# Gated convolution and attention mixer followed by a routed 64-expert layer

A Trainium2 kernel in Tile, and a series of changes to it. Each change is traced through the code, then its result is given.

The kernel normalises 512 tokens held in `xt`, and projects them in `units`, each a closure that `run_units` calls in order. `run_units` calls `stage` for a unit's weights up to one weight-bearing unit ahead; `stage` loads them by DMA and splits them into `wh` and `wl`, so that products of split operands keep accuracy on TensorE. Pools of tagged tiles give each tag a fixed number of slots, a tile takes its slot at its first write, and the dependencies traced from the code order engines and DMAs. The mixer runs rotary attention over 8 heads with convolution units as fillers, then merges both through gates into `xt`. The second part routes each token to two of 64 experts, gathers and scatters tokens by matmul, and handles crowded experts in a dynamic loop.

## The inputs

The reference program's inputs, by name, type and shape:

~~~text
x: float32 [1, 512, 1024]
norm1_g: float32 [1, 1024]
w_in: float32 [1, 1024, 6656]
conv_w: float32 [1, 3, 1024]
q_norm_g: float32 [1, 128]
k_norm_g: float32 [1, 128]
w_conv_out: float32 [1, 1024, 1024]
w_attn_out: float32 [1, 1024, 1024]
w_o: float32 [1, 1024, 1024]
norm2_g: float32 [1, 1024]
w_group: float32 [1, 1024, 8]
w_router: float32 [1, 1024, 64]
w1: float32 [1, 64, 1024, 512]
w3: float32 [1, 64, 1024, 512]
w2: float32 [1, 64, 512, 1024]
~~~

## The kernel

This version passes the check below.

~~~python
from contextlib import ExitStack
import numpy as np
import concourse.bass as bass
import concourse.tile as tile
from concourse import mybir
from concourse.masks import make_identity
from concourse._compat import with_exitstack
F32 = mybir.dt.float32
F32R = mybir.dt.float32r
BF16 = mybir.dt.bfloat16
I32 = mybir.dt.int32
AF = mybir.ActivationFunctionType
OP = mybir.AluOpType
AX = mybir.AxisListType.X
PSUM = bass.MemoryType.PSUM
P = 128
T = 512
NT = T // P
D = 1024
NK = D // P
HD = 128
NH = 8
NKV = 2
EPS = 1e-6
NE = 64
NG = 8
FE = 512
CAP = 32
LOADS = (0, 1, 2, 4, 5)
CUTS = (0, 256, 512, 768, 1024)
OVB = 128
C_CB, C_CC, C_CX, C_Q, C_K, C_V, C_GC, C_GA = 0, 1024, 2048, 3072, 4096, 4352, 4608, 5632
@with_exitstack
def block_kernel(ctx, tc, x, norm1_g, w_in, conv_w, q_norm_g, k_norm_g, w_conv_out,
                 w_attn_out, w_o, norm2_g, w_group, w_router, w1, w3, w2, rope, out):
    nc = tc.nc
    V, A, G, TE = nc.vector, nc.scalar, nc.gpsimd, nc.tensor
    x = x[0]
    out = out[0]
    w_in, w_conv_out, w_attn_out, w_o = w_in[0], w_conv_out[0], w_attn_out[0], w_o[0]
    w1, w3, w2 = w1[0], w3[0], w2[0]
    cst = ctx.enter_context(tc.tile_pool(name="cst", bufs=1))
    big = ctx.enter_context(tc.tile_pool(name="big", bufs=1))
    ps = ctx.enter_context(tc.tile_pool(name="ps", bufs=1, space=PSUM))
    def slot(i, shape, dt, name):
        return big.tile(shape, dt, tag=f"s{i}", name=name)
    def octet(i, dt, name):
        whole = slot(i, [P, NK, T], dt, name)
        return lambda k: whole[:, k, :]
    def bank(i, name):
        return ps.tile([P, 512], F32, tag=f"b{i}", name=name)
    def ring(ids):
        n = [0]
        def take(name):
            n[0] += 1
            return bank(ids[(n[0] - 1) % len(ids)], name)
        return take
    pa, psx, pt = ring((0, 1, 2, 3)), ring((4, 5)), ring((6, 7))
    def mm(o, l, r, start, stop):
        return TE.matmul(o, l, r, start=start, stop=stop)
    xt = cst.tile([P, NT, D], F32, name="xt")
    def load_x(t):
        nc.sync.dma_start(xt[:, t, :], x[t * P:(t + 1) * P, :])
    load_x(0)
    load_x(1)
    g1 = cst.tile([P, NK], F32, name="g1")
    A.dma_start(g1, norm1_g[0].rearrange("(k p) -> p k", p=P), allow_slow_non_contiguous=True)
    identr = cst.tile([P, P], F32R, name="identr")
    ident = identr.bitcast(F32)
    ones = cst.tile([P, 1], F32, name="ones")
    V.memset(ones, 1.0)
    nhalf = cst.tile([P, NT], F32, name="nhalf")
    V.memset(nhalf, -0.5)
    warm = cst.tile([P, 1], F32, name="warm")
    g2 = cst.tile([P, NK], F32, name="g2")
    g2j = cst.tile([P, NK], F32, name="g2j")
    cw = cst.tile([P, 3, NK], F32, name="cw")
    wr = cst.tile([P, NK, NG + NE], F32, name="wr")
    gp = {nm: cst.tile([P, 2], F32, name=f"gp{nm}") for nm in "kq"}
    def load_constants():
        for nm, src in (("k", k_norm_g), ("q", q_norm_g)):
            g = src[0].rearrange("(i two) -> two i", two=2)
            for h in range(2):
                for j in range(2):
                    nc.sync.dma_start(gp[nm][h * 64:(h + 1) * 64, j:j + 1], g[(h + j) % 2, :, None],
                                      allow_slow_non_contiguous=True)
        nc.sync.dma_start(cw, conv_w[0].rearrange("w (k p) -> p w k", p=P), allow_slow_non_contiguous=True)
        nc.sync.dma_start(g2, norm2_g[0].rearrange("(k p) -> p k", p=P), allow_slow_non_contiguous=True)
        nc.sync.dma_start(g2j, norm2_g[0].rearrange("(p j) -> p j", j=NK))
        nc.sync.dma_start(wr[:, :, 0:NG], w_group[0].rearrange("(k p) e -> p k e", p=P))
        nc.sync.dma_start(wr[:, :, NG:], w_router[0].rearrange("(k p) e -> p k e", p=P))
        G.tensor_tensor(wr, wr, g2[:, :, None].to_broadcast([P, NK, NG + NE]), op=OP.mult)
    mixer = ExitStack()
    pools = {}
    def open_pool(stack, nm):
        pools[nm] = stack.enter_context(tc.tile_pool(name=nm, bufs=1))
    open_pool(mixer, "wk")
    open_pool(mixer, "st")
    def wtile(name, tag="w", bufs=4, shape=None, dt=F32):
        return pools["wk"].tile(shape or [P, T], dt, tag=tag, name=name, bufs=bufs)
    rp = wtile("rp", "rp", 1, [P, 2, T])
    eye = wtile("eye")[:, :P]
    with tc.high_priority():
        make_identity(nc, eye)
        V.tensor_copy(identr, eye)
    late_x = [lambda: (load_x(2), load_x(3)), lambda: None]
    iog = cst.tile([P, NG], F32, name="iog")
    G.iota(iog, pattern=[[1, NG]], base=-NG, channel_multiplier=0, allow_small_or_imprecise_dtypes=True)
    io32 = cst.tile([P, CAP], F32, name="io32")
    G.iota(io32, pattern=[[1, CAP]], base=0, channel_multiplier=0, allow_small_or_imprecise_dtypes=True)
    iorow = wtile("iorow")[:, :P]
    G.iota(iorow, pattern=[[1, P]], base=0, channel_multiplier=-1, allow_small_or_imprecise_dtypes=True)
    tri = cst.tile([P, P], BF16, name="tri")
    V.tensor_scalar(tri, iorow, 0.0, None, op0=OP.is_gt)
    onesb = cst.tile([P, 1], BF16, name="onesb")
    V.memset(onesb, 1.0)
    def stage(src, perm=False):
        shape = [P, src.shape[1], src.shape[2]]
        raw = pools["st"].tile(shape, F32, tag="raw", name="raw", bufs=2)
        nc.sync.dma_start(raw, src)
        if late_x:
            late_x.pop()()
        wh = pools["st"].tile(shape, F32R, tag="wh", name="wh", bufs=2)
        wl = pools["st"].tile(shape, F32R, tag="wl", name="wl", bufs=2)
        r, h, l = raw, wh, wl
        if perm:
            r = r.rearrange("p k (i two) -> p k two i", two=2)
            h = h.rearrange("p k (two i) -> p k two i", two=2)
            l = l.rearrange("p k (two i) -> p k two i", two=2)
        A.copy(h, r)
        V.tensor_tensor(l, r, h.bitcast(F32), op=OP.subtract)
        return wh, wl
    def cols(w, c0, n=P, k0=0, k1=NK, perm=False):
        return w.rearrange("(k p) c -> p k c", p=P)[:, k0:k1, c0:c0 + n], perm
    def proj(o, wt, m):
        wh, wl = wt
        for k in range(NK):
            mh, ml = m(k)
            mm(o, wh[:, k, :], mh, k == 0, False)
            mm(o, wh[:, k, :], ml, False, False)
            mm(o, wl[:, k, :], mh, False, k == NK - 1)
    def split(h, l, full):
        A.copy(h, full)
        V.tensor_tensor(l, full, h.bitcast(F32), op=OP.subtract)
    units = []
    def unit(fn, src=None):
        units.append((fn, src))
    def run_units(ahead=1):
        todo = [i for i, (_, src) in enumerate(units) if src is not None]
        ready = {}
        for i, (fn, src) in enumerate(units):
            while todo and (todo[0] <= i or len([j for j in ready if j > i]) < ahead):
                j = todo.pop(0)
                ready[j] = stage(*units[j][1])
            if src is None:
                fn()
            else:
                fn(ready.pop(i))
        units.clear()
    uH, uL = (slot(i, [P, NK, T], F32R, f"u{i}") for i in (0, 1))
    def u(k):
        return uH[:, k, :], uL[:, k, :]
    ss = cst.tile([P, NT], F32, name="ss")
    var = cst.tile([P, NT], F32, name="var")
    rstd = cst.tile([P, NT], F32, name="rstd")
    diags = {}
    def norm_stat(t):
        c = slice(t, t + 1)
        sq = wtile("sq", "q", 1, [P, D])
        A.activation(sq, xt[:, t, :], AF.Square, accum_out=ss[:, c])
        V.tensor_scalar(var[:, c], ss[:, c], 1.0 / D, EPS, op0=OP.mult, op1=OP.add)
        G.tensor_tensor(rstd[:, c], var[:, c], nhalf[:, c], op=OP.pow)
    def norm_diag(t):
        diags[t] = wtile("diag", "z", 1, [P, 4, P])[:, 0, :]
        V.tensor_scalar(diags[t], ident, rstd[:, t:t + 1], None, op0=OP.mult)
    def norm_in(t):
        dg = diags.pop(t)
        for b in range(2):
            tp = pt("tpu")
            tpv = tp.rearrange("p (k c) -> p k c", k=4)
            for k in range(4):
                mm(tpv[:, k, :], xt[:, t, (4 * b + k) * P:(4 * b + k + 1) * P], dg, True, True)
            f = wtile("f")
            fv = f.rearrange("p (k c) -> p k c", k=4)
            V.tensor_tensor(fv, tpv, g1[:, 4 * b:4 * b + 4, None].to_broadcast([P, 4, P]), op=OP.mult)
            h = uH[:, 4 * b:4 * b + 4, t * P:(t + 1) * P]
            l = uL[:, 4 * b:4 * b + 4, t * P:(t + 1) * P]
            A.copy(h, fv)
            (G if b else V).tensor_tensor(l, fv, h.bitcast(F32), op=OP.subtract)
    rk = slot(6, [P, 4, T], F32, "rk")
    def rope_tables_in():
        nc.sync.dma_start(rk[:, 2:4, :], rope.rearrange("a p t -> p a t"))
        load_constants()
        for nm, dst in (("k", rk), ("q", rp)):
            for j in range(2):
                V.tensor_scalar(dst[:, j, :], rk[:, 2 + j, :], gp[nm][:, j:j + 1], None, op0=OP.mult)
    def rope_apply(o, tab):
        xw = wtile("xw")
        A.copy(xw[64:128, :], o[0:64, :])
        A.copy(xw[0:64, :], o[64:128, :])
        sq = wtile("sq")
        A.activation(sq, o, AF.Square)
        f = wtile("f")
        V.tensor_tensor(f, o, tab[:, 0, :], op=OP.mult)
        G.tensor_tensor(xw, xw, tab[:, 1, :], op=OP.mult)
        V.tensor_tensor(f, f, xw, op=OP.add)
        return f, sq
    def norm_rstd(sq):
        st_ps = pt("st_ps")
        for t in range(NT):
            mm(st_ps[:, t:t + 1], sq[:, t * P:(t + 1) * P], ones[:, 0:1], True, True)
        r = wtile("r", "r", 2, [P, 3, NT])
        V.tensor_scalar(r[:, 0, :], st_ps[:, 0:NT], 1.0 / HD, EPS, op0=OP.mult, op1=OP.add)
        G.tensor_tensor(r[:, 1, :], r[:, 0, :], nhalf, op=OP.pow)
        return r
    kv = slot(2, [P, 4, 1024], F32R, "kv")
    kH, kL, vH, vL = (kv[:, i, :] for i in range(4))
    vacc = []
    def v_unit(half):
        def f(wt):
            if half == 0:
                vacc.extend(pa("o_v") for _ in range(NT))
            for t in range(NT):
                if half == 0:
                    if t + 2 < NT:
                        norm_stat(t + 2)
                    norm_in(t)
                    if t + 2 < NT:
                        norm_diag(t + 2)
                o = vacc[t]
                c = slice(t * P, (t + 1) * P)
                for k in range(4):
                    kk = 4 * half + k
                    mh, ml = u(kk)
                    mm(o[:, :256], mh[:, c], wt[0][:, k, :], kk == 0, False)
                    mm(o[:, :256], ml[:, c], wt[0][:, k, :], False, False)
                    mm(o[:, :256], mh[:, c], wt[1][:, k, :], False, kk == NK - 1)
                if half == 1:
                    split(vH[:, t * 256:(t + 1) * 256], vL[:, t * 256:(t + 1) * 256], o[:, :256])
            if half == 0:
                rope_tables_in()
        unit(f, cols(w_in, C_V, 256, 4 * half, 4 * half + 4))
    kpart = {}
    def k_unit(g):
        def f(wt):
            o = pa("o_k")
            proj(o, wt, u)
            kpart[g] = rope_apply(o, rk)
        unit(f, cols(w_in, C_K + g * HD, perm=True))
    def k_norm_unit(g):
        def f():
            fk, sq = kpart.pop(g)
            r = norm_rstd(sq)
            bc = pt("bc")
            for t in range(NT):
                mm(bc[:, t * P:(t + 1) * P], r[:, 1, t:t + 1].to_broadcast([P, P]), ident, True, True)
            V.tensor_tensor(fk, fk, bc, op=OP.mult)
            split(kH[:, g * T:(g + 1) * T], kL[:, g * T:(g + 1) * T], fk)
        unit(f)
    OH, OL = octet(3, F32R, "OH"), octet(4, F32R, "OL")
    heads = {}
    def q_unit(h):
        def f(wt):
            o = pa("o_q")
            proj(o, wt, u)
            fq, sq = rope_apply(o, rp)
            q = wtile("q", "q", 1, [P, 2, T], F32R)
            split(q[:, 0], q[:, 1], fq)
            heads[h] = (q, sq)
        unit(f, cols(w_in, C_Q + h * HD, perm=True))
    def rstd_unit(h):
        def f():
            q, sq = heads.pop(h)
            r = norm_rstd(sq)
            V.tensor_scalar(r[:, 2, :], r[:, 1, :], -float(HD) ** -0.5, None, op0=OP.mult)
            V.tensor_scalar(r[:, 1, :], r[:, 1, :], float(HD) ** -0.5, None, op0=OP.mult)
            heads[h] = (q, r, [])
        unit(f)
    def score(h, t):
        q, r, ps_ = heads[h]
        kc = slice((h // 4) * T, (h // 4 + 1) * T)
        c = slice(t * P, (t + 1) * P)
        s = pa("s")
        mm(s, q[:, 0, c], kH[:, kc], True, False)
        mm(s, q[:, 0, c], kL[:, kc], False, False)
        mm(s, q[:, 1, c], kH[:, kc], False, True)
        m = wtile("m", "m", 8, [P, 4])
        V.reduce_max(m[:, 0:1], s, axis=AX)
        V.tensor_scalar(m[:, 1:2], m[:, 0:1], r[:, 2, t:t + 1], None, op0=OP.mult)
        if not soft:
            soft.append(slot(5, [P, 2, NT, T], F32, "p"))
        p = soft[0][:, h % 2, t, :]
        A.activation(p, s, AF.Exp, bias=m[:, 1:2], scale=r[:, 1, t:t + 1], accum_out=m[:, 2:3])
        V.reciprocal(m[:, 3:4], m[:, 2:3])
        V.tensor_scalar(p, p, m[:, 3:4], None, op0=OP.mult)
        ps_.append(p)
    pps, soft = {}, []
    def turn(h, t):
        if t == 0:
            pps[h] = slot(6, [P, 2, NT, T], F32R, "pp")
        p = heads[h][2][t]
        c = slice(t * P, (t + 1) * P)
        tp = (psx if t % 2 else pt)("tp_p")
        tpv = tp.rearrange("p (k c) -> p k c", k=4)
        for k in range(4):
            TE.transpose(tpv[:, k, :], p[:, k * P:(k + 1) * P], ident)
        hi = pps[h][:, 0, :, c]
        A.copy(hi, tpv)
        V.tensor_tensor(pps[h][:, 1, :, c], tpv, hi.bitcast(F32), op=OP.subtract)
    def turn_score_unit(h, half):
        def f():
            for t in (2 * half, 2 * half + 1):
                if h >= 0:
                    turn(h, t)
                if h + 1 < NH:
                    score(h + 1, t)
        unit(f)
    def pv_unit(h):
        g = h // 4
        def f():
            heads.pop(h)
            pp = pps.pop(h)
            o = pa("o_pv")
            for k in range(4):
                vc = slice(k * 256 + g * HD, k * 256 + (g + 1) * HD)
                mm(o, vH[:, vc], pp[:, 0, k, :], k == 0, False)
                mm(o, vH[:, vc], pp[:, 1, k, :], False, False)
                mm(o, vL[:, vc], pp[:, 0, k, :], False, k == 3)
            split(OH(h), OL(h), o)
        unit(f)
    cbH, cbL = octet(7, F32R, "cbH"), octet(8, F32R, "cbL")
    conv = {}
    def cbz(k):
        return cbH(k), cbL(k)
    def cc_unit(k):
        def f(wt):
            o = pa("o_cc")
            proj(o, wt, u)
            conv[k] = wtile("cc", "z", 1)
            A.copy(conv[k], o)
        unit(f, cols(w_in, C_CC + k * P))
    def cx_unit(k):
        def f(wt):
            o = pa("o_cx")
            proj(o, wt, u)
            m, z = wtile("mz"), conv[k]
            V.tensor_tensor(m, o, z, op=OP.mult)
            V.tensor_scalar(z, m, cw[:, 1, k:k + 1], None, op0=OP.mult)
            V.scalar_tensor_tensor(z[:, 1:T], m[:, 0:T - 1], cw[:, 0, k:k + 1], z[:, 1:T], op0=OP.mult, op1=OP.add)
            V.scalar_tensor_tensor(z[:, 0:T - 1], m[:, 1:T], cw[:, 2, k:k + 1], z[:, 0:T - 1],
                                   op0=OP.mult, op1=OP.add)
        unit(f, cols(w_in, C_CX + k * P))
    def cb_unit(k):
        def f(wt):
            o = pa("o_cb")
            proj(o, wt, u)
            fz = wtile("f")
            V.tensor_tensor(fz, o, conv.pop(k), op=OP.mult)
            split(*cbz(k), fz)
        unit(f, cols(w_in, C_CB + k * P))
    fillers = [(fn, k) for k in range(NK) for fn in (cc_unit, cx_unit, cb_unit)]
    def fill(n=1):
        for _ in range(n):
            if fillers:
                fn, k = fillers.pop(0)
                fn(k)
    for t in range(2):
        with tc.high_priority():
            norm_stat(t)
            norm_diag(t)
    v_unit(0)
    v_unit(1)
    k_unit(0)
    k_unit(1)
    k_norm_unit(0)
    fill()
    k_norm_unit(1)
    for h in range(-1, NH):
        if h + 1 < NH:
            q_unit(h + 1)
            fill()
            rstd_unit(h + 1)
        turn_score_unit(h, 0)
        fill()
        turn_score_unit(h, 1)
        if h >= 0:
            fill()
            pv_unit(h)
    gates = {}
    def gate_unit(nm, i, c0, k):
        def f(wt):
            o = pa("o_g")
            proj(o, wt, u)
            if nm not in gates:
                gates[nm] = octet(i, F32, nm)
            A.activation(gates[nm](k), o, AF.Sigmoid)
        unit(f, cols(w_in, c0 + k * P))
    def yc_unit(k):
        def f(wt):
            o = pa("o_yc")
            proj(o, wt, cbz)
            g = gates["gc"](k)
            V.tensor_tensor(g, o, g, op=OP.mult)
        unit(f, cols(w_conv_out, k * P))
    merged = []
    def m_of(k):
        return merged[k // 4][:, 0, k % 4, :], merged[k // 4][:, 1, k % 4, :]
    def ya_unit(k):
        def f(wt):
            o = pa("o_ya")
            proj(o, wt, lambda j: (OH(j), OL(j)))
            if not merged:
                merged.extend(slot(7 + i, [P, 2, 4, T], F32R, f"m{i}") for i in range(2))
            fm = wtile("f")
            V.tensor_tensor(fm, o, gates["ga"](k), op=OP.mult)
            G.tensor_tensor(fm, fm, gates["gc"](k), op=OP.add)
            split(*m_of(k), fm)
        unit(f, cols(w_attn_out, k * P))
    ss2 = cst.tile([P, 2, NT], F32, name="ss2")
    NL = NG + NE
    lps = []
    oacc = []
    oh = {}
    def o_mm(t, n, kk):
        wh, wl = oh[kk]
        mh, ml = m_of(kk)
        c = slice(t * P, (t + 1) * P)
        nsl = slice(n * 512, (n + 1) * 512)
        o = oacc[2 * t + n]
        mm(o, mh[:, c], wh[:, 0, nsl], kk == 0, False)
        mm(o, ml[:, c], wh[:, 0, nsl], False, False)
        mm(o, mh[:, c], wl[:, 0, nsl], False, kk == NK - 1)
    tb = ring((1, 2, 3))
    def x1_add(t, n):
        nsl = slice(n * 512, (n + 1) * 512)
        V.tensor_tensor(xt[:, t, nsl], oacc[2 * t + n], xt[:, t, nsl], op=OP.add)
    def x1_sumsq(t, n):
        A.activation(wtile("sq1"), xt[:, t, n * 512:(n + 1) * 512], AF.Square, accum_out=ss2[:, n, t:t + 1])
    def logits(t, n):
        tp = tb("tp_x")
        tpv = tp.rearrange("p (k c) -> p k c", k=4)
        for k in range(4):
            TE.transpose(tpv[:, k, :], xt[:, t, n * 512 + k * P:n * 512 + (k + 1) * P], ident)
        xT = wtile("xT", "w")
        xTv = xT.rearrange("p (k c) -> p k c", k=4)
        A.copy(xTv, tpv)
        if not lps:
            lps.append(bank(0, "lps"))
        for k in range(4):
            mm(lps[0][:, t * NL:(t + 1) * NL], xTv[:, k, :], wr[:, 4 * n + k, :], n == 0 and k == 0, n == 1 and k == 3)
    def o_unit(kk):
        def f(wt):
            oh[kk] = wt
            if kk == 0:
                oacc.extend(bank(i, "o_o") for i in range(8))
            if kk < NK - 2:
                for t in range(NT):
                    for n in range(2):
                        o_mm(t, n, kk)
            elif kk == NK - 1:
                A.activation(warm, gates["ga"](NK - 1)[:, 0:1], AF.Exp)
                def last(t, n):
                    for j in (NK - 2, NK - 1):
                        o_mm(t, n, j)
                    x1_add(t, n)
                def logits_of(t):
                    for n in range(2):
                        logits(t, n)
                        x1_sumsq(t, n)
                last(0, 0), last(0, 1)
                last(1, 0), last(1, 1)
                logits_of(0)
                last(2, 0), last(2, 1)
                logits_of(1)
                last(3, 0)
                logits_of(2)
                last(3, 1)
                logits(3, 0)
                logits(3, 1)
                x1_sumsq(3, 0)
                x1_sumsq(3, 1)
        unit(f, (w_o.rearrange("(k p) c -> p k c", p=P)[:, kk:kk + 1, :], False))
    order = [5, 0, 1, 3, 4, 2, 6, 7, 8]
    names = ("w1", "w3", "w2")
    wtiles = {}
    def weight_tile(i):
        shape = [P, 4, D] if i % 3 == 2 else [P, NK, FE]
        nm = f"{names[i % 3]}_{i // 3}"
        if i == len(order):
            return pools["mp"].tile(shape, F32, tag="acc", name=nm)
        return slot(order[(i if i < len(order) else i - 1) % len(order)], shape, F32, nm)
    def weight_source(i, e):
        if i % 3 == 2:
            return w2[e].rearrange("(p c) d -> p c d", c=4)
        return (w1, w3)[i % 3][e].rearrange("(p j) f -> p j f", j=NK)
    def rows(tile):
        return [tile[:, k, :] for k in range(tile.shape[1])]
    def load_weight(i):
        src = weight_source(i, i // 3)
        tile = weight_tile(i)
        cuts = CUTS if i == 3 * NE - 1 else (0, src.shape[2])
        for c0, c1 in zip(cuts, cuts[1:]):
            nc.sync.dma_start(tile[:, :, c0:c1], src[:, :, c0:c1])
        wtiles[i] = rows(tile)
    def load_unit(i):
        unit(lambda: load_weight(i))
    load_unit(0)
    for k in range(NK):
        gate_unit("gc", 2, C_GC, k)
        yc_unit(k)
    for k in range(NK):
        gate_unit("ga", 6, C_GA, k)
    for k in range(NK):
        ya_unit(k)
        if k in (1, 3):
            load_unit(1 + k // 2)
    nload = 3
    for kk in range(NK):
        o_unit(kk)
        if kk in LOADS:
            load_unit(nload)
            nload += 1
    run_units()
    mixer.close()
    open_pool(ctx, "mp")
    mp = pools["mp"]
    while nload < 10:
        load_weight(nload)
        nload += 1
    V.tensor_tensor(ss, ss2[:, 0, :], ss2[:, 1, :], op=OP.add)
    V.tensor_scalar(var, ss, 1.0 / D, EPS, op0=OP.mult, op1=OP.add)
    rstd2 = cst.tile([P, NT], F32, name="rstd2")
    G.tensor_tensor(rstd2, var, nhalf, op=OP.pow)
    lv = lps[0][:, :NT * NL].rearrange("p (t e) -> p t e", t=NT)
    lgr = lv[:, :, 0:NG]
    lex = lv[:, :, NG:].rearrange("p t (g j) -> p t g j", g=NG)
    small = [P, NT, NG]
    wide = [P, NT, NG, NG]
    def mt(nm, shape=None, dt=F32):
        return mp.tile(shape or small, dt, name=nm)
    def row_max(v, nm):
        mx = mt(f"mx{nm}", [P, NT])
        V.reduce_max(mx, v, axis=AX)
        return mx
    def first_onehot(v, nm, mx=None):
        mx = mx or row_max(v, nm)
        e = mt(f"oh{nm}")
        V.tensor_tensor(e, v, mx[:, :, None].to_broadcast(small), op=OP.is_ge)
        V.tensor_tensor(e, e, iog[:, None, :].to_broadcast(small), op=OP.mult)
        im = mt(f"im{nm}", [P, NT])
        V.tensor_reduce(im, e, axis=AX, op=OP.min)
        V.tensor_tensor(e, iog[:, None, :].to_broadcast(small), im[:, :, None].to_broadcast(small), op=OP.is_equal)
        return mx, e
    mg = row_max(lgr, "g")
    M0 = mt("M0", [P, NT, 1], BF16)
    f0 = mt("f0", [P, NT, 1])
    gt0 = mt("gt0")
    V.tensor_copy(f0, lex[:, :, 0, 0:1])
    V.tensor_tensor(gt0, lex[:, :, 0, :], f0.to_broadcast(small), op=OP.is_gt)
    V.reduce_sum(f0[:, :, 0], gt0, axis=AX)
    V.tensor_tensor(gt0[:, :, 0:1], lgr[:, :, 0:1], mg[:, :, None], op=OP.is_ge)
    V.scalar_tensor_tensor(M0, f0, 1.0, gt0[:, :, 0:1], op0=OP.is_le, op1=OP.mult)
    def keep_busy(n):
        for _ in range(n):
            tc.keep_in_program_order(mm(busy[:, 0:P], ident, xt[:, 0, 0:P], True, True))
    busy = pt("busy")
    keep_busy(8)
    def positions(mask, n, nm):
        o = psx(f"pos{nm}")
        for t in range(NT):
            for i in range(t):
                mm(o[:, t * n:(t + 1) * n], onesb.to_broadcast([P, P]), mask[:, i, :], i == 0, False)
            mm(o[:, t * n:(t + 1) * n], tri, mask[:, t, :], t == 0, True)
        r = mt(f"posm{nm}", [P, NT, n])
        V.tensor_scalar(r, mask, -4096.0, 4096.0, op0=OP.mult, op1=OP.add)
        V.tensor_tensor(r, r, o[:, :NT * n].rearrange("p (t e) -> p t e", t=NT), op=OP.add)
        return r
    shp = [P, NT, 4, CAP]
    pos0 = positions(M0, 1, "0")
    keep_busy(5)
    shp0 = [P, NT, CAP]
    pR0 = mp.tile(shp0, F32, tag="pR", name="pR0", bufs=2)
    V.tensor_tensor(pR0, pos0.to_broadcast(shp0), io32[:, None, :].to_broadcast(shp0), op=OP.is_equal)
    V.tensor_tensor(pR0, pR0, rstd2[:, :, None].to_broadcast(shp0), op=OP.mult)
    def gather_expert(pr_, first=False):
        o = (psx if first else pa)("o_x")
        for t in range(NT):
            for q in range(4):
                mm(o[32 * q:32 * q + 32, 0:256], pr_[:, t, :], xt[:, t, q * 256:(q + 1) * 256], t == 0, t == NT - 1)
        if first:
            keep_busy(3)
        return o
    def gathered(o):
        xs = mp.tile([P, NK, CAP], F32, tag="xs", name="xs", bufs=2)
        A.copy(xs, o[:, 0:256].rearrange("p (i j) -> p j i", j=NK))
        X = mp.tile([P, NK, CAP], F32, tag="X", name="X", bufs=2)
        V.transpose(X.rearrange("p j s -> p (j s)"), xs.rearrange("p j i -> p (j i)"))
        V.tensor_tensor(X, X, g2j[:, :, None].to_broadcast([P, NK, CAP]), op=OP.mult)
        return X
    X0 = gathered(gather_expert(pR0, True))
    _, og = first_onehot(lgr, "g", mg)
    pr = mt("pr", wide)
    V.tensor_tensor(pr.rearrange("p t j g -> p t g j"), lex, og[:, :, :, None].to_broadcast(wide), op=OP.mult)
    sel = mt("sel")
    V.reduce_sum(sel, pr, axis=AX)
    m1, o1 = first_onehot(sel, "1")
    V.scalar_tensor_tensor(sel, o1, -3.0e38, sel, op0=OP.mult, op1=OP.add)
    m2, o2 = first_onehot(sel, "2")
    oj = mt("oj")
    V.tensor_tensor(oj, o1, o2, op=OP.add)
    ex = mt("ex")
    V.tensor_tensor(ex, lgr, mg[:, :, None].to_broadcast(small), op=OP.subtract)
    V.tensor_tensor(ex, ex, rstd2[:, :, None].to_broadcast(small), op=OP.mult)
    A.activation(ex, ex, AF.Exp)
    wa = mt("wa", [P, NT])
    wb = mt("wb", [P, NT])
    V.tensor_tensor(wb, m2, m1, op=OP.subtract)
    V.tensor_tensor(wb, wb, rstd2, op=OP.mult)
    A.activation(wb, wb, AF.Exp)
    A.activation(warm, wb[:, 0:1], AF.Silu)
    M = mt("M", wide, BF16)
    V.tensor_tensor(M, og[:, :, :, None].to_broadcast(wide), oj[:, :, None, :].to_broadcast(wide), op=OP.mult)
    Mf = M.rearrange("p t g j -> p t (g j)")
    def finish_routing():
        posm = positions(Mf, NE, "")
        pg = mt("pg", [P, NT])
        V.reduce_sum(pg, ex, axis=AX)
        V.reciprocal(pg, pg)
        V.tensor_scalar(wa, wb, 1.0, None, op0=OP.add)
        V.reciprocal(wa, wa)
        V.tensor_tensor(wa, wa, pg, op=OP.mult)
        V.tensor_tensor(wb, wa, wb, op=OP.mult)
        V.tensor_tensor(o1, o1, wa[:, :, None].to_broadcast(small), op=OP.mult)
        V.tensor_tensor(o2, o2, wb[:, :, None].to_broadcast(small), op=OP.mult)
        V.tensor_tensor(o1, o1, o2, op=OP.add)
        W = pr
        V.tensor_tensor(W, og[:, :, :, None].to_broadcast(wide), o1[:, :, None, :].to_broadcast(wide), op=OP.mult)
        return posm, W.rearrange("p t g j -> p t (g j)")
    io128 = mp.tile([P, P], F32, name="io128")
    G.iota(io128, pattern=[[1, P]], base=0, channel_multiplier=0, allow_small_or_imprecise_dtypes=True)
    def overflow_table():
        trif = mp.tile([NE, NE], F32, name="trif")
        G.iota(trif, pattern=[[1, NE]], base=0, channel_multiplier=-1, allow_small_or_imprecise_dtypes=True)
        V.tensor_scalar(trif, trif, 0.0, None, op0=OP.is_ge)
        i64 = mp.tile([NE, NE], F32, name="i64")
        cnt_ps = psx("cnt_ps")
        for t in range(NT):
            mm(cnt_ps[:NE, 0:1], Mf[:, t, :], onesb, t == 0, t == NT - 1)
        cnt = mp.tile([NE, 4], F32, name="cnt")
        nblk = mp.tile([NE, 2], F32, name="nblk")
        V.tensor_copy(cnt[:, 0:1], cnt_ps[:NE, 0:1])
        for i in range(4):
            V.tensor_scalar(cnt[:, 1:2] if i else nblk[:, 0:1], cnt[:, 0:1], float(CAP + OVB * i), None, op0=OP.is_gt)
            if i:
                V.tensor_tensor(nblk[:, 0:1], nblk[:, 0:1], cnt[:, 1:2], op=OP.add)
        tab_ps = psx("tab_ps")
        mm(tab_ps[:NE, 0:1], trif, nblk[:, 0:1], True, True)
        V.tensor_copy(cnt[:, 2:3], tab_ps[:NE, 0:1])
        V.tensor_scalar(i64, io128[:NE, :NE], cnt[:, 2:3], None, op0=OP.is_ge)
        tab2 = psx("tab2")
        mm(tab2[:, 0:NE], ones[:NE, 0:1].to_broadcast([NE, P]), i64, True, True)
        mm(tab2[:, NE:2 * NE], nblk[:, 0:1].to_broadcast([NE, P]), i64, True, True)
        mm(tab2[:, 2 * NE:2 * NE + 1], ones[:NE, 0:1].to_broadcast([NE, P]), nblk[:, 0:1], True, True)
        ov_base = mp.tile([P, NE], F32, name="ov_base")
        V.tensor_tensor(ov_base, io128[:, :NE], tab2[:, NE:2 * NE], op=OP.subtract)
        V.tensor_scalar(ov_base, ov_base, float(OVB), float(CAP), op0=OP.mult, op1=OP.add)
        ov_tab = mp.tile([1, NE + 1], I32, name="ov_tab")
        V.tensor_scalar(ov_tab[:, 0:NE], tab2[0:1, 0:NE], float(NE - 1), None, op0=OP.min)
        V.tensor_copy(ov_tab[:, NE:NE + 1], tab2[0:1, 2 * NE:2 * NE + 1])
        return ov_base, ov_tab
    def gather(prv):
        X = mp.tile([P, NK, P], F32, tag="Y", name="Xo", bufs=2)
        for b in range(2):
            o = pa("o_x")
            ov = o.rearrange("p (k c) -> p k c", k=4)
            for j in range(4):
                for t in range(NT):
                    mm(ov[:, j, :], xt[:, t, 4 * b + j::NK], prv[:, t, :], t == 0, t == NT - 1)
            V.tensor_tensor(X[:, 4 * b:4 * b + 4, :], ov, g2j[:, 4 * b:4 * b + 4, None].to_broadcast([P, 4, P]),
                            op=OP.mult)
        return X
    def scatter_banks(pwv):
        tp = pt("tp_s")
        tpv = tp.rearrange("p (k c) -> p k c", k=4)
        for t in range(NT):
            TE.transpose(tpv[:, t, :], pwv[:, t, :], ident)
        return tpv
    def scatter_matrix(pwv):
        S = mp.tile([P, NT, P], F32, tag="S", name="S", bufs=1)
        A.copy(S, scatter_banks(pwv))
        return S
    def acc_at(t, n):
        return acc[:, t, n * 512:(n + 1) * 512]
    def combine_at(S, Y, t, n, first=False):
        nsl = slice(n * 512, (n + 1) * 512)
        o = pa("o_c")
        mm(o, S[:, t, :], Y[:, nsl], True, True)
        V.tensor_tensor(acc_at(t, n), o, xt[:, t, nsl] if first else acc_at(t, n), op=OP.add)
    def combine(S, Y, first=False):
        for t in range(NT):
            for n in range(2):
                combine_at(S, Y, t, n, first)
    def slots_of(posm, gq):
        p0 = mp.tile(shp, F32, tag="p0", name="p0")
        es = slice(4 * gq, 4 * gq + 4)
        for t in range(NT):
            V.tensor_tensor(p0[:, t], posm[:, t, es, None].to_broadcast(shp[:1] + shp[2:]),
                            io32[:, None, :].to_broadcast(shp[:1] + shp[2:]), op=OP.is_equal)
        return p0
    def weigh(p0, gq):
        es = slice(4 * gq, 4 * gq + 4)
        for t in range(NT):
            G.tensor_tensor(p0[:, t], p0[:, t], W[:, t, es, None].to_broadcast(shp[:1] + shp[2:]), op=OP.mult)
        return p0.rearrange("p t e s -> p t (e s)")
    def prepare_gather(p0, eng):
        pR = mp.tile([P, NT, P], F32, tag="pR", name="pR", bufs=2)
        eng.tensor_tensor(pR, p0.rearrange("p t e s -> p t (e s)"), rstd2[:, :, None].to_broadcast([P, NT, P]),
                        op=OP.mult)
        return [lambda el=el: gather_expert(pR[:, :, el * CAP:(el + 1) * CAP]) for el in range(4)]
    def hidden(X, a, b, meanwhile=None, take=None):
        h = (take or psx)("h")
        for o0, wt_ in ((0, a), (P, b)):
            for k in range(NK):
                for q in range(4):
                    (pin if take else (lambda i: i))(mm(h[32 * q:32 * q + 32, o0:o0 + P], X[:, k, :],
                       wt_[k][:, q * P:(q + 1) * P], k == 0, k == NK - 1))
        sg = mp.tile([P, P], F32, tag="sg", name="sg", bufs=2)
        A.activation(sg, h[:, 0:P], AF.Silu)
        sp = mp.tile([P, P], F32, tag="sp", name="sp", bufs=1)
        V.tensor_tensor(sp.rearrange("p (c i) -> p c i", c=4), h[:, P:2 * P].rearrange("p (i c) -> p c i", c=4),
                        sg.rearrange("p (i c) -> p c i", c=4), op=OP.mult)
        gt = mp.tile([P, P], F32, tag="gt", name="gt", bufs=2)
        V.transpose(gt, sp)
        o = meanwhile() if meanwhile else None
        return gt, o
    def expert(el, X, ws, Y, meanwhile):
        a, b, c = ws
        gt, o = hidden(X, a, b, meanwhile=meanwhile)
        X = gathered(o) if meanwhile else None
        y = psx("y")
        for k in range(4):
            for q in range(4):
                mm(y[32 * q:32 * q + 32, 0:256], gt[:, k * CAP:(k + 1) * CAP],
                   c[k][:, q * 256:(q + 1) * 256], k == 0, k == 3)
        for q in range(4):
            d = Y[el * CAP:(el + 1) * CAP, q * 256:(q + 1) * 256]
            A.copy(d, y[32 * q:32 * q + 32, 0:256])
        return X
    pin = tc.keep_in_program_order
    def combine_two(S, Y):
        for t in range(NT):
            for n in range(2):
                nsl = slice(n * 512, (n + 1) * 512)
                o = pa("o_c")
                mm(o, S[:2 * CAP, t, :], Y[:2 * CAP, nsl], True, True)
                V.tensor_tensor(acc_at(t, n), o, acc_at(t, n), op=OP.add)
    def last_scatter():
        p = slot(spare[0], [P, NT, 4, CAP], F32, "p_last")
        for t in range(NT):
            for i in range(2):
                e = NE - 2 + i
                half = [P, 2, CAP]
                V.tensor_tensor(p[:, t, 2 * i:2 * i + 2], posm[:, t, e:e + 1, None].to_broadcast(half),
                                io32[:, None, :].to_broadcast(half), op=OP.is_equal)
        pv = p.rearrange("p t e s -> p t (e s)")
        S = slot(spare[1], [P, NT, P], F32R, "S_last")
        A.copy(S, scatter_banks(pv))
        o = pt("w_last")
        for t in range(NT):
            mm(o[:, 0:2], pv[:, t, :], W[:, t, NE - 2:NE], t == 0, t == NT - 1)
        ws = mp.tile([P, 1], F32, name="w_last")
        for i in range(2):
            A.copy(ws[64 * i:64 * i + 64, :], o[64 * i:64 * i + 64, i:i + 1])
        return S, ws
    PIECES = list(zip(CUTS, CUTS[1:]))
    def last_two(i, gt, c, y, qs):
        for q in qs:
            c0, c1 = PIECES[q]
            for k in range(4):
                r = 64 * i + 32 * (k % 2)
                pin(mm(y[q // 2][r:r + 32, 256 * (q % 2):256 * (q % 2) + 256], gt[:, k * CAP:(k + 1) * CAP], c[k][:, c0:c1],
                       k < 2, k > 1))
    def finish_last(X, ws, gt2, c2, y, Sl, wl):
        a, b, c = ws
        kept = [bank(q, "o_k") for q in range(4)]
        for q, (c0, c1) in enumerate(PIECES):
            pin(mm(kept[q].rearrange("p (t c) -> p t c", t=2), ident, acc[:, 2:4, c0:c1], True, False))
        gt, _ = hidden(X, a, b, take=lambda nm: bank(7, nm))
        last_two(0, gt2, c2, y, (2, 3))
        hl = slot(spare[2], [P, 4, 2, 256], F32R, "y_last")
        ov = out.rearrange("(t p) d -> p t d", p=P)
        def out_of(q):
            last_two(1, gt, c, y, (q,))
            yq = y[q // 2][:, 256 * (q % 2):256 * (q % 2) + 256]
            pin(A.activation(hl[:, q, 0, :], yq, AF.Copy, scale=wl))
            pin(V.scalar_tensor_tensor(hl[:, q, 1, :], yq, wl, hl[:, q, 0, :].bitcast(F32), op0=OP.mult, op1=OP.subtract))
        def spread(q):
            c0, c1 = PIECES[q]
            o = bank(6 + q % 2, "o_c")
            for t in range(NT):
                d = (o if t < 2 else kept[q])[:, 256 * (t % 2):256 * (t % 2) + 256]
                pin(mm(d, Sl[:, t, :], hl[:, q, 0, :], t < 2, False))
                pin(mm(d, Sl[:, t, :], hl[:, q, 1, :], False, t != 2))
            for h, src in enumerate((o, kept[q])):
                d = acc[:, 2 * h:2 * h + 2, c0:c1]
                sv = src.rearrange("p (t c) -> p t c", t=2)
                if h:
                    pin(A.copy(d, sv))
                else:
                    pin(V.tensor_tensor(d, sv, d, op=OP.add))
                (A if h and q == 3 else nc.sync).dma_start(ov[:, 2 * h:2 * h + 2, c0:c1], d)
        out_of(0)
        for q in range(4):
            if q < 3:
                out_of(q + 1)
            spread(q)
    def store_at(t, n):
        nc.sync.dma_start(out[t * P:(t + 1) * P, n * 512:(n + 1) * 512], acc_at(t, n))
    def overflow(tiles):
        n = nc.values_load(ov_tab[0:1, NE:NE + 1], min_val=0, max_val=32)
        with tc.For_i(0, n, 1) as i:
            e = nc.values_load(ov_tab[0:1, bass.ds(i, 1)], min_val=0, max_val=NE - 1)
            p0 = mp.tile(shp, F32, tag="p0", name="p0o", bufs=1).rearrange("p t e s -> p t (e s)")
            pb = mp.tile([P, NT], F32, name="pb")
            V.tensor_scalar(pb, posm[:, :, bass.ds(e, 1)].rearrange("p t o -> p (t o)"),
                            ov_base[:, bass.ds(i, 1)], None, op0=OP.subtract)
            for t in range(NT):
                V.tensor_scalar(p0[:, t, :], io128, pb[:, t:t + 1], None, op0=OP.is_equal)
            pR = mp.tile([P, NT, P], F32, tag="pR", name="pRo", bufs=2)
            V.tensor_tensor(pR, p0, rstd2[:, :, None].to_broadcast([P, NT, P]), op=OP.mult)
            X = gather(pR)
            V.tensor_tensor(p0, p0, W[:, :, bass.ds(e, 1)].to_broadcast([P, NT, P]), op=OP.mult)
            S = scatter_matrix(p0)
            for i, w in enumerate((w1, w3, w2)):
                src = w[bass.ds(e, 1)].rearrange("o (c p) d -> p (o c) d" if i == 2 else "o (p j) f -> p (o j) f", p=P)
                nc.sync.dma_start(tiles[i], src)
            a, b, c = (rows(t) for t in tiles)
            h1, h3 = pa("h1o"), pa("h3o")
            for o, wt_ in ((h1, a), (h3, b)):
                for k in range(NK):
                    mm(o, X[:, k, :], wt_[k], k == 0, k == NK - 1)
            Y = mp.tile([P, D], F32, tag="Y", name="Yo", bufs=2)
            sg = mp.tile([P, FE], F32, tag="p0", name="sgo", bufs=1)
            A.activation(sg, h1, AF.Silu)
            V.tensor_tensor(sg, h3, sg, op=OP.mult)
            tp = pt("tp_o")
            for k in range(4):
                TE.transpose(tp[:, k * P:(k + 1) * P], sg[:, k * P:(k + 1) * P], ident)
            gt = mp.tile([P, FE], F32, tag="pR", name="gto", bufs=2)
            V.tensor_copy(gt, tp)
            for nn in range(2):
                o = pa("yo")
                nsl = slice(nn * 512, (nn + 1) * 512)
                for k in range(4):
                    mm(o, gt[:, k * P:(k + 1) * P], c[k][:, nsl], k == 0, k == 3)
                A.copy(Y[:, nsl], o)
            combine(S, Y)
            store()
    def store():
        for t in range(NT):
            for n in range(2):
                store_at(t, n)
    spare = [order[(3 * NE - 1 + i) % len(order)] for i in range(3)]
    acc = Y = None
    for e in range(NE):
        while nload < min(3 * e + 3, 3 * NE):
            load_weight(nload)
            nload += 1
        if e == 0:
            X = X0
        elif e % 4 == 0:
            S = scatter_matrix(weigh(p0, e // 4))
        elif e % 4 == 3 and e < NE - 1:
            p0 = slots_of(posm, e // 4 + 1)
            gathers = prepare_gather(p0, G)
        if e % 4 == 0:
            Y = mp.tile([P, D], F32, tag="Y", name="Y", bufs=2)
        ws = [wtiles.pop(3 * e + i) for i in range(3)]
        if e == NE - 1:
            finish_last(X, ws, gt2, c2, y2, Sl, wl)
            break
        if e == NE - 2:
            c2 = ws[2]
            gt2, o = hidden(X, ws[0], ws[1], meanwhile=gathers[3])
            X = gathered(o)
            y2 = [bank(4 + i, "y") for i in range(2)]
            last_two(0, gt2, c2, y2, (0, 1))
            continue
        X = expert(e % 4, X, ws, Y, gathers[(e + 1) % 4] if e else None)
        if e == NE - 3:
            combine_two(S, Y)
            Sl, wl = last_scatter()
        if e == 0:
            posm, W = finish_routing()
            p0 = slots_of(posm, 0)
            gathers = prepare_gather(p0, V)
            X = gathered(gathers[1]())
            S = scatter_matrix(weigh(p0, 0))
        if e == 3:
            acc = mp.tile([P, NT, D], F32, tag="acc", name="acc")
        if e % 4 == 3:
            combine(S, Y, e == 3)
        if e == 7:
            ov_base, ov_tab = overflow_table()
    overflow([slot(i, [P, 4, D] if i == 2 else [P, NK, FE], F32, f"ov{i}") for i in range(3)])
def rope_tables():
    rows = T // 64
    row = np.repeat(np.arange(rows, dtype=np.float32), 64)
    col = np.tile(np.arange(64, dtype=np.float32), rows)
    inv = (np.float32(10000.0) ** (-np.arange(0, 64, 2, dtype=np.float32) / np.float32(64))).astype(np.float32)
    ang = np.concatenate([row[:, None] * inv, col[:, None] * inv], axis=-1).astype(np.float32)
    c, s = np.cos(ang).T, np.sin(ang).T
    return np.ascontiguousarray(np.stack([np.concatenate([c, c]), np.concatenate([-s, s])]).astype(np.float32))
_INS = ['x', 'norm1_g', 'w_in', 'conv_w', 'q_norm_g', 'k_norm_g', 'w_conv_out', 'w_attn_out', 'w_o',
        'norm2_g', 'w_group', 'w_router', 'w1', 'w3', 'w2']
def kernel(**inputs):
    import concourse.bacc as bacc
    from concourse.bass_utils import run_bass_kernel_spmd
    nc = bacc.Bacc("TRN2", target_bir_lowering=False, num_devices=1)
    arrays, args = {}, []
    given = {n: np.ascontiguousarray(inputs[n]) for n in _INS}
    given["rope"] = rope_tables()
    for name, a in given.items():
        arrays[f"in_{name}"] = a
        args.append(nc.dram_tensor(f"in_{name}", a.shape, mybir.dt.from_np(a.dtype), kind="ExternalInput").ap())
    args.append(nc.dram_tensor("out_0", (1, T, D), F32, kind="ExternalOutput").ap())
    with tile.TileContext(nc) as tc:
        block_kernel(tc, *args)
    r = run_bass_kernel_spmd(nc, [arrays], core_ids=[0])
    return r.results[0]["out_0"]
~~~

## The check

Each version is built for the chip and then run in the instruction-level simulator with its race detector on. The run must end, and the outputs must be finite and agree with the reference within bounds. A version can fail by a data race (a PSUM bank conflict among them), a semaphore race, a deadlock, NaN or inf, wrong values, a read of memory that it has not written, or a refusal by the build. The simulator fills memory that was never written with NaN and refuses most reads of bytes that still belong to an earlier tile. Tile gives a tile its slot at its first write; tiles of one tag take their slots in the order in which the code first writes them, while other ready work may be reordered; a deadlock over slots is found when the kernel is built.

## Change 1, to the kernel above

~~~diff
--- before.py
+++ after.py
@@ -62,7 +62,6 @@
     def load_x(t):
         nc.sync.dma_start(xt[:, t, :], x[t * P:(t + 1) * P, :])
     load_x(0)
-    load_x(1)
     g1 = cst.tile([P, NK], F32, name="g1")
     A.dma_start(g1, norm1_g[0].rearrange("(k p) -> p k", p=P), allow_slow_non_contiguous=True)
     identr = cst.tile([P, P], F32R, name="identr")
~~~

The early call `load_x(1)` is deleted, leaving `load_x(0)` ahead of the constants and `load_x(2)`, `load_x(3)` in `late_x`. Two things are to be checked: whether every row block of `xt` that `norm_stat` and `norm_in` read has been written by a load traced before the read, and whether `late_x.pop()` issues its remaining loads before `v_unit(0)` reaches the blocks they fill.

`load_x(t)` writes `xt[:, t, :]` and nothing else of `xt`. The calls are `load_x(0)` at the top and `load_x(2)`, `load_x(3)` from `late_x`, so the DMAs fill blocks 0, 2 and 3 of `NT` = 4. Before `run_units`, the loop `for t in range(2):` calls `norm_stat(t)`. At t = 1 its `A.activation(sq, xt[:, t, :], AF.Square, accum_out=ss[:, c])` reads 1024 floats per partition of block 1, which is not in that set. The tile got its slot from `load_x(0)`, so the build accepts the read, and there is no write for it to wait on.

`late_x.pop()` takes from the end: first `lambda: None`, then the two loads. At i = 0 `run_units` stages units 0 and 1 before calling unit 0, so both loads are traced ahead of `norm_stat(2)` and `norm_stat(3)`. That place holds.

`norm_in(1)` also reads block 1, but its `dg` descends from the activation above through `rstd[:, 1:2]`. The activation therefore meets the unwritten bytes of `xt` first.

Verdict: it reads memory that it has not written, or goes out of bounds.

Result: the version read memory that it had not written, or went out of bounds.

~~~text
RuntimeError: Attempt to read data for sbuf tensor xt_64 (id: 6) accessed memory that's uninitialized
~~~

## Change 2, to the kernel above

~~~diff
--- before.py
+++ after.py
@@ -100,20 +100,11 @@
         return pools["wk"].tile(shape or [P, T], dt, tag=tag, name=name, bufs=bufs)
     rp = wtile("rp", "rp", 1, [P, 2, T])
     eye = wtile("eye")[:, :P]
+    pin = tc.keep_in_program_order
     with tc.high_priority():
         make_identity(nc, eye)
         V.tensor_copy(identr, eye)
-    late_x = [lambda: (load_x(2), load_x(3)), lambda: None]
-    iog = cst.tile([P, NG], F32, name="iog")
-    G.iota(iog, pattern=[[1, NG]], base=-NG, channel_multiplier=0, allow_small_or_imprecise_dtypes=True)
-    io32 = cst.tile([P, CAP], F32, name="io32")
-    G.iota(io32, pattern=[[1, CAP]], base=0, channel_multiplier=0, allow_small_or_imprecise_dtypes=True)
-    iorow = wtile("iorow")[:, :P]
-    G.iota(iorow, pattern=[[1, P]], base=0, channel_multiplier=-1, allow_small_or_imprecise_dtypes=True)
-    tri = cst.tile([P, P], BF16, name="tri")
-    V.tensor_scalar(tri, iorow, 0.0, None, op0=OP.is_gt)
-    onesb = cst.tile([P, 1], BF16, name="onesb")
-    V.memset(onesb, 1.0)
+    late_x = [lambda: None, lambda: [load_x(t) for t in range(1, NT)]]
     def stage(src, perm=False):
         shape = [P, src.shape[1], src.shape[2]]
         raw = pools["st"].tile(shape, F32, tag="raw", name="raw", bufs=2)
@@ -160,26 +151,32 @@
     uH, uL = (slot(i, [P, NK, T], F32R, f"u{i}") for i in (0, 1))
     def u(k):
         return uH[:, k, :], uL[:, k, :]
+    warmup = psx("warmup")
     ss = cst.tile([P, NT], F32, name="ss")
     var = cst.tile([P, NT], F32, name="var")
     rstd = cst.tile([P, NT], F32, name="rstd")
-    diags = {}
+    xn = slot(8, [P, NT, D], F32, "xn")
+    for _ in range(14):
+        pin(mm(warmup[:, 0:P], ident, ident, True, True))
     def norm_stat(t):
         c = slice(t, t + 1)
         sq = wtile("sq", "q", 1, [P, D])
         A.activation(sq, xt[:, t, :], AF.Square, accum_out=ss[:, c])
-        V.tensor_scalar(var[:, c], ss[:, c], 1.0 / D, EPS, op0=OP.mult, op1=OP.add)
+        i = V.tensor_scalar(var[:, c], ss[:, c], 1.0 / D, EPS, op0=OP.mult, op1=OP.add)
         G.tensor_tensor(rstd[:, c], var[:, c], nhalf[:, c], op=OP.pow)
-    def norm_diag(t):
-        diags[t] = wtile("diag", "z", 1, [P, 4, P])[:, 0, :]
-        V.tensor_scalar(diags[t], ident, rstd[:, t:t + 1], None, op0=OP.mult)
+        return i
+    def norm_scale(t):
+        return [V.tensor_scalar(xn[:, t, b * T:(b + 1) * T], xt[:, t, b * T:(b + 1) * T], rstd[:, t:t + 1], None,
+                                op0=OP.mult) for b in range(2)]
+    with tc.high_priority():
+        pin(norm_stat(0))
+        pin(norm_scale(0)[0])
     def norm_in(t):
-        dg = diags.pop(t)
         for b in range(2):
             tp = pt("tpu")
             tpv = tp.rearrange("p (k c) -> p k c", k=4)
             for k in range(4):
-                mm(tpv[:, k, :], xt[:, t, (4 * b + k) * P:(4 * b + k + 1) * P], dg, True, True)
+                TE.transpose(tpv[:, k, :], xn[:, t, (4 * b + k) * P:(4 * b + k + 1) * P], ident)
             f = wtile("f")
             fv = f.rearrange("p (k c) -> p k c", k=4)
             V.tensor_tensor(fv, tpv, g1[:, 4 * b:4 * b + 4, None].to_broadcast([P, 4, P]), op=OP.mult)
@@ -222,11 +219,14 @@
                 vacc.extend(pa("o_v") for _ in range(NT))
             for t in range(NT):
                 if half == 0:
+                    if t == 0:
+                        norm_stat(1)
+                        norm_scale(1)
                     if t + 2 < NT:
                         norm_stat(t + 2)
                     norm_in(t)
                     if t + 2 < NT:
-                        norm_diag(t + 2)
+                        norm_scale(t + 2)
                 o = vacc[t]
                 c = slice(t * P, (t + 1) * P)
                 for k in range(4):
@@ -237,7 +237,7 @@
                     mm(o[:, :256], mh[:, c], wt[1][:, k, :], False, kk == NK - 1)
                 if half == 1:
                     split(vH[:, t * 256:(t + 1) * 256], vL[:, t * 256:(t + 1) * 256], o[:, :256])
-            if half == 0:
+            if half == 1:
                 rope_tables_in()
         unit(f, cols(w_in, C_V, 256, 4 * half, 4 * half + 4))
     kpart = {}
@@ -247,10 +247,14 @@
             proj(o, wt, u)
             kpart[g] = rope_apply(o, rk)
         unit(f, cols(w_in, C_K + g * HD, perm=True))
+    def k_stat_unit(g):
+        def f():
+            fk, sq = kpart.pop(g)
+            kpart[g] = fk, norm_rstd(sq)
+        unit(f)
     def k_norm_unit(g):
         def f():
-            fk, sq = kpart.pop(g)
-            r = norm_rstd(sq)
+            fk, r = kpart.pop(g)
             bc = pt("bc")
             for t in range(NT):
                 mm(bc[:, t * P:(t + 1) * P], r[:, 1, t:t + 1].to_broadcast([P, P]), ident, True, True)
@@ -364,16 +368,24 @@
             if fillers:
                 fn, k = fillers.pop(0)
                 fn(k)
-    for t in range(2):
-        with tc.high_priority():
-            norm_stat(t)
-            norm_diag(t)
+    iog = cst.tile([P, NG], F32, name="iog")
+    G.iota(iog, pattern=[[1, NG]], base=-NG, channel_multiplier=0, allow_small_or_imprecise_dtypes=True)
+    io32 = cst.tile([P, CAP], F32, name="io32")
+    G.iota(io32, pattern=[[1, CAP]], base=0, channel_multiplier=0, allow_small_or_imprecise_dtypes=True)
+    iorow = wtile("iorow")[:, :P]
+    G.iota(iorow, pattern=[[1, P]], base=0, channel_multiplier=-1, allow_small_or_imprecise_dtypes=True)
+    tri = cst.tile([P, P], BF16, name="tri")
+    V.tensor_scalar(tri, iorow, 0.0, None, op0=OP.is_gt)
+    onesb = cst.tile([P, 1], BF16, name="onesb")
+    V.memset(onesb, 1.0)
     v_unit(0)
     v_unit(1)
     k_unit(0)
     k_unit(1)
+    k_stat_unit(0)
+    k_stat_unit(1)
+    fill()
     k_norm_unit(0)
-    fill()
     k_norm_unit(1)
     for h in range(-1, NH):
         if h + 1 < NH:
@@ -746,7 +758,6 @@
             d = Y[el * CAP:(el + 1) * CAP, q * 256:(q + 1) * 256]
             A.copy(d, y[32 * q:32 * q + 32, 0:256])
         return X
-    pin = tc.keep_in_program_order
     def combine_two(S, Y):
         for t in range(NT):
             for n in range(2):
~~~

Input normalisation now scales `xt` into `xn` and transposes that, with warm-up matmuls added and the `x` loads, rope tables, iotas and key statistics rescheduled. Two things are to be checked: whether `xn` is fully written before `norm_in` reads it and released before `cbL` takes tag `s8`, and whether the `r` and `w` slots suffice for the tiles `kpart` holds across `k_stat_unit` and `k_norm_unit`.

`norm_scale(t)` writes two halves of 512 columns, all 1024 of `xn[:, t, :]`. Block 0 is written before `run_units`. In `v_unit(0)` the order is `norm_scale(1)`, `norm_in(0)`, `norm_scale(2)`, `norm_in(1)`, `norm_scale(3)`, `norm_in(2)`, `norm_in(3)`, so each block precedes its transposes. The first `late_x.pop()` loads blocks 1 to 3 in `stage`, ahead of that unit. `cbL` is first written by `split` in `cb_unit(0)`, queued by the third `fill()`. It waits for `norm_in(3)`, which needs nothing from `cbL`; both tiles are 16 KiB per partition.

Tag `r` has 2 slots. The two `k_stat_unit` calls take them, and the next `r` comes in `rstd_unit(0)`, after both `k_norm_unit` calls have read theirs.

Tag `w` has 4. When group 1's `f` is due, `sq` and `f` of group 0 and `xw` and `sq` of group 1 hold them. `norm_rstd` in `k_stat_unit(0)` frees the first `sq` through four matmuls into `st_ps` that need no `w` tile, so that `f` gets its slot. Both places hold.

Verdict: it passes the check.

Result: the version passed the check.

## Change 3, on top of change 2

~~~diff
--- before.py
+++ after.py
@@ -62,7 +62,6 @@
     def load_x(t):
         nc.sync.dma_start(xt[:, t, :], x[t * P:(t + 1) * P, :])
     load_x(0)
-    load_x(1)
     g1 = cst.tile([P, NK], F32, name="g1")
     A.dma_start(g1, norm1_g[0].rearrange("(k p) -> p k", p=P), allow_slow_non_contiguous=True)
     identr = cst.tile([P, P], F32R, name="identr")
@@ -105,6 +104,16 @@
         make_identity(nc, eye)
         V.tensor_copy(identr, eye)
     late_x = [lambda: None, lambda: [load_x(t) for t in range(1, NT)]]
+    iog = cst.tile([P, NG], F32, name="iog")
+    G.iota(iog, pattern=[[1, NG]], base=-NG, channel_multiplier=0, allow_small_or_imprecise_dtypes=True)
+    io32 = cst.tile([P, CAP], F32, name="io32")
+    G.iota(io32, pattern=[[1, CAP]], base=0, channel_multiplier=0, allow_small_or_imprecise_dtypes=True)
+    iorow = wtile("iorow")[:, :P]
+    G.iota(iorow, pattern=[[1, P]], base=0, channel_multiplier=-1, allow_small_or_imprecise_dtypes=True)
+    tri = cst.tile([P, P], BF16, name="tri")
+    V.tensor_scalar(tri, iorow, 0.0, None, op0=OP.is_gt)
+    onesb = cst.tile([P, 1], BF16, name="onesb")
+    V.memset(onesb, 1.0)
     def stage(src, perm=False):
         shape = [P, src.shape[1], src.shape[2]]
         raw = pools["st"].tile(shape, F32, tag="raw", name="raw", bufs=2)
~~~

The early `load_x(1)` is deleted, and the block creating `iog`, `io32`, `iorow`, `tri` and `onesb` is inserted before `stage` while the later copy stays. Two things are to be checked: whether each first `cst` tile of a repeated name releases its single slot before its second is written, and whether `late_x` loads `xt[:, 1, :]` before `norm_stat(1)` reads it.

The first `iog` and `io32` are each accessed by one `G.iota`, the first `tri` by one `V.tensor_scalar` and the first `onesb` by one `V.memset`. The later copy rebinds all four names before `run_units()`, so `first_onehot`, `slots_of` and `positions` read the second tiles. Each first tile is released once its sole write is done. That write depends on no second tile, so the single `cst` slot of each name passes on. `iorow` uses tag `w`: `eye` and two `iorow` tiles need three of its four slots, and each `iorow` is freed by its `tri`.

`late_x` is `[lambda: None, lambda: [load_x(t) for t in range(1, NT)]]`, and `pop()` takes the last entry first. At i = 0 `run_units` calls `stage` for units 0 and 1 before the closure of `v_unit(0)`. The first of those calls traces `load_x(1)`, `load_x(2)` and `load_x(3)`.

`norm_stat(1)` is traced inside that closure, so its activation waits on the DMA into `xt[:, 1, :]`. Ahead of `run_units`, the eager `norm_stat(0)` and `norm_scale(0)` use block 0, which `load_x(0)` fills.

Verdict: it passes the check.

Result: the version passed the check.

## Change 4, on top of change 2

~~~diff
--- before.py
+++ after.py
@@ -62,7 +62,6 @@
     def load_x(t):
         nc.sync.dma_start(xt[:, t, :], x[t * P:(t + 1) * P, :])
     load_x(0)
-    load_x(1)
     g1 = cst.tile([P, NK], F32, name="g1")
     A.dma_start(g1, norm1_g[0].rearrange("(k p) -> p k", p=P), allow_slow_non_contiguous=True)
     identr = cst.tile([P, P], F32R, name="identr")
@@ -156,8 +155,6 @@
     var = cst.tile([P, NT], F32, name="var")
     rstd = cst.tile([P, NT], F32, name="rstd")
     xn = slot(8, [P, NT, D], F32, "xn")
-    for _ in range(14):
-        pin(mm(warmup[:, 0:P], ident, ident, True, True))
     def norm_stat(t):
         c = slice(t, t + 1)
         sq = wtile("sq", "q", 1, [P, D])
~~~

The early `load_x(1)` and the loop of fourteen pinned matmuls into `warmup` are deleted, while the `psx("warmup")` call remains. Two things are to be checked: whether the load in `late_x` fills `xt[:, 1, :]` before `norm_stat(1)` reads it, and whether a `warmup` tile that is never written leaves tag `b4` free for later tiles of the `psx` ring.

`late_x.pop()` removes the last entry first, and that entry is `lambda: [load_x(t) for t in range(1, NT)]`. At i = 0 the `while` in `run_units` stages unit 0 because `todo[0] <= i`, then unit 1 because 0 < `ahead`, and only then calls the closure of `v_unit(0)`. The load of `xt[:, 1, :]` is traced in the first of those two `stage` calls. `norm_stat(1)` is traced in the closure at t = 0, so its activation has a write to wait on. The eager `norm_stat(0)` and `norm_scale(0)` read block 0, which `load_x(0)` writes.

`psx("warmup")` advances the ring's counter to 1 and returns a tile of tag `b4`. A tile takes its slot at its first write, and this tile gets none, so it occupies no bank.

The next `psx` tiles come from `turn`: `turn(0, 1)` takes `b5` and `turn(0, 3)` takes `b4`. The latter finds its bank free. The deleted matmuls wrote only `warmup[:, 0:P]`, a value outside the computation, so the results of `norm_in` and all that follows keep their inputs.

Verdict: it passes the check.

Result: the version passed the check.

## Change 5, on top of change 2

~~~diff
--- before.py
+++ after.py
@@ -62,7 +62,6 @@
     def load_x(t):
         nc.sync.dma_start(xt[:, t, :], x[t * P:(t + 1) * P, :])
     load_x(0)
-    load_x(1)
     g1 = cst.tile([P, NK], F32, name="g1")
     A.dma_start(g1, norm1_g[0].rearrange("(k p) -> p k", p=P), allow_slow_non_contiguous=True)
     identr = cst.tile([P, P], F32R, name="identr")
~~~

The early `load_x(1)` is deleted, so block 1 of `xt` is loaded only through the list in `late_x`. Two things are to be checked: whether the `late_x.pop()` in `stage` that runs the loads is traced before `v_unit(0)` calls `norm_stat(1)`, and whether no instruction traced before `run_units` reads any block of `xt` other than block 0.

Unit 0 is `v_unit(0)`. At i = 0 `run_units` calls `stage` for unit 0, since `todo[0] <= i`, and for unit 1, since no staged unit lies ahead. It calls the closure of unit 0 after both. The list `late_x` holds two entries and `pop()` takes the second one first, so the first `stage` traces `load_x(1)`, `load_x(2)` and `load_x(3)`. In the closure, `norm_stat(1)` and `norm_scale(1)` come at t = 0, and their reads of `xt[:, 1, :]` wait for that DMA's completion. `norm_stat(2)` and `norm_stat(3)` follow on the same terms.

Apart from `load_x(0)`, the instructions traced ahead of `run_units` are constants, the iotas, the fourteen matmuls on `ident`, and the pinned pair `norm_stat(0)` and `norm_scale(0)`. That pair indexes `xt` with t = 0, which `load_x(0)` fills at the top. The calls `v_unit(0)` through `o_unit(kk)` only append closures to `units`, so their reads are traced later.

The deleted DMA and the one in `late_x` copy the same 128 rows of `x` to the same place. Every reader of block 1 still follows one complete write of it.

Verdict: it passes the check.

Result: the version passed the check.

## Change 6, on top of change 5

~~~diff
--- before.py
+++ after.py
@@ -236,7 +236,7 @@
                     mm(o[:, :256], mh[:, c], wt[1][:, k, :], False, kk == NK - 1)
                 if half == 1:
                     split(vH[:, t * 256:(t + 1) * 256], vL[:, t * 256:(t + 1) * 256], o[:, :256])
-            if half == 1:
+            if half == 0:
                 rope_tables_in()
         unit(f, cols(w_in, C_V, 256, 4 * half, 4 * half + 4))
     kpart = {}
~~~

The call to `rope_tables_in` moves from the end of the second half of `v_unit` to the end of its first half. Two things are to be checked: whether `gp` and `rk[:, 2:4, :]` are loaded before the `tensor_scalar` calls that build `rk` and `rp`, and whether the earlier first write of `rk` still precedes every other tile of tag `s6`.

`rope_tables_in` first issues the DMA into `rk[:, 2:4, :]`, then calls `load_constants()`. There, for each of `"k"` and `"q"`, four DMAs fill two groups of 64 partitions by two columns, which is all of `gp[nm]`. The four `V.tensor_scalar` calls that read `rk[:, 2 + j, :]` and `gp[nm][:, j:j + 1]` stand after both in the same function. Their read-after-write dependencies travel with the call, so it can stand at the end of either half.

The DMA into `rk[:, 2:4, :]` is the first write in tag `s6`. The other tiles of that tag are `pp`, first written by `A.copy(hi, tpv)` in `turn(0, 0)`, and later `ga` and expert weights. All come after `k_unit(1)`, the last reader of `rk`, so the single slot is taken and released in the same sequence.

Between the two positions lie the `stage` call for `k_unit(0)` and `v_unit(1)`, which reads `u` and its weights, accumulates into `vacc`, and writes `vH` and `vL` in tag `s2`. Neither touches `rk`, `rp` or `gp`. `k_unit(0)` and `q_unit(0)`, which read the tables, are traced afterwards.

Verdict: it passes the check.

Result: the version passed the check.

## Change 7, on top of change 5

~~~diff
--- before.py
+++ after.py
@@ -218,9 +218,6 @@
                 vacc.extend(pa("o_v") for _ in range(NT))
             for t in range(NT):
                 if half == 0:
-                    if t == 0:
-                        norm_stat(1)
-                        norm_scale(1)
                     if t + 2 < NT:
                         norm_stat(t + 2)
                     norm_in(t)
~~~

The calls `norm_stat(1)` and `norm_scale(1)` at the first step of `v_unit(0)` are deleted. Two things are to be checked: whether `xn[:, 2, :]` and `xn[:, 3, :]` are still written before the `norm_in` calls that transpose them, and whether `rstd[:, 1:2]` and `xn[:, 1, :]` are written by some instruction before `norm_in(1)` reads `xn`.

At t = 0 the closure of `v_unit(0)` calls `norm_stat(2)`, `norm_in(0)`, `norm_scale(2)`; at t = 1 it calls `norm_stat(3)`, `norm_in(1)`, `norm_scale(3)`. `norm_in(2)` and `norm_in(3)` follow at t = 2 and t = 3. Blocks 2 and 3 of `xn` are thus written before their transposes, from rows that the first `late_x.pop()` loads.

The calls of `norm_scale` now have the arguments 0, 2 and 3, and so have those of `norm_stat`. `rstd[:, 1:2]` and `xn[:, 1, :]` fall outside both sets. `xn` holds its slot of tag `s8` from `norm_scale(0)`, and it is that tag's first tile, so the 1024 floats per partition of block 1 are still the simulator's NaN. `norm_in(1)` runs `TE.transpose(tpv[:, k, :], xn[:, t, (4 * b + k) * P:(4 * b + k + 1) * P], ident)` on them.

The transposes move these elements into `tp`, so NaN inputs give NaN outputs here. Four transposes fill all 512 columns of the first `tpu` tile of block 1 with NaN on 128 partitions.

Verdict: it produces NaN or inf.

Result: the version produced NaN or inf.

~~~text
NonfiniteError: tpu_196 has 65536 nan elements, 100%
~~~

## Change 8, on top of change 5

~~~diff
--- before.py
+++ after.py
@@ -167,9 +167,6 @@
     def norm_scale(t):
         return [V.tensor_scalar(xn[:, t, b * T:(b + 1) * T], xt[:, t, b * T:(b + 1) * T], rstd[:, t:t + 1], None,
                                 op0=OP.mult) for b in range(2)]
-    with tc.high_priority():
-        pin(norm_stat(0))
-        pin(norm_scale(0)[0])
     def norm_in(t):
         for b in range(2):
             tp = pt("tpu")
~~~

The high-priority block with the pinned `norm_stat(0)` and `norm_scale(0)` calls is deleted. Two things are to be checked: whether `xn[:, 0, :]` is written by some instruction before `norm_in(0)` transposes it, and whether `xn`, with its first write now traced inside `v_unit(0)`, still takes and releases tag `s8` ahead of `cbL`.

`norm_scale` is now called three times, all in `v_unit(0)`: `norm_scale(1)` at t = 0, then `norm_scale(t + 2)` at t = 0 and t = 1. They write blocks 1, 2 and 3 of `xn`; index 0 is outside that set, and `rstd[:, 0:1]` has likewise lost its writer. At t = 0 `norm_in(0)` transposes `xn[:, 0, :]` in eight pieces of 128 columns. Those 1024 floats per partition are still the simulator's NaN.

The first write of `xn` is now `norm_scale(1)`, traced before `norm_in(0)`, and the tile takes tag `s8` at its first write. Its last readers are the transposes of `norm_in(3)`. `cbL` is first written by `split` in `cb_unit(0)`, a later unit, and waits for that release. The slot order holds, and the build has nothing to refuse here.

What decides is the content of block 0. For b = 0 the four `TE.transpose` calls move 4 × 128 columns of NaN into `tp`, so the first `tpu` tile is NaN in all of its 128 × 512 elements, before any other block is transposed.

Verdict: it produces NaN or inf.

Result: the version produced NaN or inf.

~~~text
NonfiniteError: tpu_160 has 65536 nan elements, 100%
~~~
